# Opening of layer 0: interleaving the two halves of the pool input projection, a split across DMA queues, and a new PSUM home for the first memory K/V accumulators

A Trainium2 kernel in Tile, reviewed for correctness before it was run.

## The reference

~~~python
import jax, jax.numpy as jnp
from jax import lax
import numpy as np
D_MODEL = 1024
BATCH = 1
SEQ = 256
DEPTH = 2
N_MIXERS = 2
MEM_LEN = 256
HEAD_DIM = 64
MEM_HEADS = 4
MEM_WIDTH = MEM_HEADS * HEAD_DIM
TOK_WIDTH = D_MODEL - MEM_WIDTH
MOBA_HEADS = TOK_WIDTH // HEAD_DIM
MOBA_BLOCK = 256
MOBA_TOPK = 3
Q_CHUNK = 128
POOL_WINDOWS = (2, 4, 8, 16)
POOL_GROUPS = len(POOL_WINDOWS)
POOL_GROUP_WIDTH = TOK_WIDTH // POOL_GROUPS
D_FF = 4 * D_MODEL
ROPE_THETA = 10000.0
EPS = 1e-6
NEG = -1e30
N_POOL_LAYERS = (DEPTH + 1) // 2
N_MOBA_LAYERS = DEPTH // 2
kernel_name = "hybrid_pool_moba_memxattn_trunk"
def rms_norm(x, g):
    xf = x.astype(jnp.float32)
    y = xf * lax.rsqrt(jnp.mean(xf * xf, axis=-1, keepdims=True) + EPS)
    return (y * g.astype(jnp.float32)).astype(x.dtype)
def rope_tables(seq_len):
    pos = jnp.arange(seq_len, dtype=jnp.float32)
    inv = ROPE_THETA ** (-jnp.arange(0, HEAD_DIM, 2, dtype=jnp.float32) / HEAD_DIM)
    ang = pos[:, None] * inv[None, :]
    return jnp.cos(ang), jnp.sin(ang)
def apply_rope(x, cos, sin):
    x1, x2 = jnp.split(x, 2, axis=-1)
    c = cos.astype(x.dtype)
    s = sin.astype(x.dtype)
    return jnp.concatenate([x1 * c - x2 * s, x2 * c + x1 * s], axis=-1)
def causal_window_mean(u, w):
    S = u.shape[1]
    c = jnp.cumsum(u.astype(jnp.float32), axis=1)
    c = jnp.pad(c, ((0, 0), (1, 0), (0, 0)))
    hi = c[:, 1:]
    lo = jnp.pad(c[:, :S + 1 - w], ((0, 0), (w - 1, 0), (0, 0)))
    cnt = jnp.minimum(jnp.arange(S) + 1, w).astype(jnp.float32)[None, :, None]
    return (hi - lo) / cnt
def pool_mixer(u, w_group, scale):
    B, S, _ = u.shape
    ug = u.reshape(B, S, POOL_GROUPS, POOL_GROUP_WIDTH)
    pooled = jnp.stack([causal_window_mean(ug[:, :, g], w) for g, w in enumerate(POOL_WINDOWS)], axis=2)
    d = (pooled - ug.astype(jnp.float32)).astype(u.dtype)
    y = jnp.einsum('bsgc,gcd->bsgd', d, w_group)
    return y.reshape(B, S, TOK_WIDTH) * scale
def moba_mixer(qkv, q_gain, k_gain, cos, sin):
    B, S, _ = qkv.shape
    q, k, v = jnp.split(qkv, 3, axis=-1)
    def heads(t):
        return t.reshape(B, S, MOBA_HEADS, HEAD_DIM).transpose(0, 2, 1, 3)
    q = apply_rope(rms_norm(heads(q), q_gain), cos, sin)
    k = apply_rope(rms_norm(heads(k), k_gain), cos, sin)
    v = heads(v)
    H = MOBA_HEADS
    nb = -(-S // MOBA_BLOCK)
    pad = nb * MOBA_BLOCK - S
    kb = jnp.pad(k, ((0, 0), (0, 0), (0, pad), (0, 0))).reshape(B, H, nb, MOBA_BLOCK, HEAD_DIM)
    vb = jnp.pad(v, ((0, 0), (0, 0), (0, pad), (0, 0))).reshape(B, H, nb, MOBA_BLOCK, HEAD_DIM)
    k_mean = jnp.mean(kb.astype(jnp.float32), axis=3)
    topk = min(MOBA_TOPK, nb)
    n_chunks = S // Q_CHUNK
    scale = HEAD_DIM ** -0.5
    bi = jnp.arange(B)[:, None, None, None]
    hi = jnp.arange(H)[None, :, None, None]
    block_ids = jnp.arange(nb)
    key_off = jnp.arange(MOBA_BLOCK)
    q_off = jnp.arange(Q_CHUNK)
    def chunk(ci):
        q0 = ci * Q_CHUNK
        own = q0 // MOBA_BLOCK
        qc = lax.dynamic_slice_in_dim(q, q0, Q_CHUNK, axis=2)
        g = jnp.einsum('bhcd,bhnd->bhcn', qc.astype(jnp.float32), k_mean)
        g = jnp.where(block_ids < own, g, -jnp.inf)
        _, idx = lax.top_k(g, topk)
        valid = idx < own
        k_sel = kb[bi, hi, idx]
        v_sel = vb[bi, hi, idx]
        s_sel = jnp.einsum('bhcd,bhcjkd->bhcjk', qc, k_sel).astype(jnp.float32) * scale
        s_sel = jnp.where(valid[..., None], s_sel, NEG)
        k_own = lax.dynamic_index_in_dim(kb, own, axis=2, keepdims=False)
        v_own = lax.dynamic_index_in_dim(vb, own, axis=2, keepdims=False)
        s_own = jnp.einsum('bhcd,bhkd->bhck', qc, k_own).astype(jnp.float32) * scale
        qpos = q0 + q_off
        kpos = own * MOBA_BLOCK + key_off
        s_own = jnp.where(kpos[None, :] <= qpos[:, None], s_own, NEG)
        s = jnp.concatenate([s_sel.reshape(B, H, Q_CHUNK, topk * MOBA_BLOCK), s_own], axis=-1)
        p = jax.nn.softmax(s, axis=-1).astype(v.dtype)
        p_sel = p[..., :topk * MOBA_BLOCK].reshape(B, H, Q_CHUNK, topk, MOBA_BLOCK)
        p_own = p[..., topk * MOBA_BLOCK:]
        return (jnp.einsum('bhcjk,bhcjkd->bhcd', p_sel, v_sel)
                + jnp.einsum('bhck,bhkd->bhcd', p_own, v_own))
    out = lax.map(chunk, jnp.arange(n_chunks))
    out = jnp.transpose(out, (1, 2, 0, 3, 4)).reshape(B, H, S, HEAD_DIM)
    return out.transpose(0, 2, 1, 3).reshape(B, S, TOK_WIDTH)
def mem_cross_attention(qm, mem_n, w_mem_kv, q_gain, k_gain):
    B, S, _ = qm.shape
    M = mem_n.shape[1]
    k, v = jnp.split(mem_n @ w_mem_kv, 2, axis=-1)
    q = rms_norm(qm.reshape(B, S, MEM_HEADS, HEAD_DIM), q_gain)
    k = rms_norm(k.reshape(B, M, MEM_HEADS, HEAD_DIM), k_gain)
    v = v.reshape(B, M, MEM_HEADS, HEAD_DIM)
    s = jnp.einsum('bshd,bmhd->bhsm', q, k).astype(jnp.float32) * (HEAD_DIM ** -0.5)
    p = jax.nn.softmax(s, axis=-1).astype(v.dtype)
    o = jnp.einsum('bhsm,bmhd->bshd', p, v)
    return o.reshape(B, S, MEM_WIDTH)
def setup_inputs(seed: int = 0) -> dict:
    key = jax.random.key(seed)
    ks = jax.random.split(key, 20)
    f32 = jnp.float32
    def w(k, shape, fan_in):
        return jax.random.normal(k, shape, f32) * (fan_in ** -0.5)
    def gain(k, shape):
        return 1.0 + 0.1 * jax.random.normal(k, shape, f32)
    return {
        "x": jax.random.normal(ks[0], (BATCH, SEQ, D_MODEL), f32),
        "mem": jax.random.normal(ks[1], (BATCH, MEM_LEN, D_MODEL), f32),
        "g_mix": gain(ks[2], (DEPTH, D_MODEL)),
        "g_mem": gain(ks[3], (DEPTH, D_MODEL)),
        "g_mlp": gain(ks[4], (DEPTH, D_MODEL)),
        "w_in_pool": w(ks[5], (N_POOL_LAYERS, D_MODEL, TOK_WIDTH + MEM_WIDTH), D_MODEL),
        "w_pool_group": w(ks[6], (N_POOL_LAYERS, POOL_GROUPS, POOL_GROUP_WIDTH, POOL_GROUP_WIDTH), POOL_GROUP_WIDTH),
        "pool_scale": gain(ks[7], (N_POOL_LAYERS, TOK_WIDTH)),
        "w_in_moba": w(ks[8], (N_MOBA_LAYERS, D_MODEL, 3 * TOK_WIDTH + MEM_WIDTH), D_MODEL),
        "moba_q_gain": gain(ks[9], (N_MOBA_LAYERS, HEAD_DIM)),
        "moba_k_gain": gain(ks[10], (N_MOBA_LAYERS, HEAD_DIM)),
        "w_mem_kv": w(ks[11], (DEPTH, D_MODEL, 2 * MEM_WIDTH), D_MODEL),
        "mem_q_gain": gain(ks[12], (DEPTH, HEAD_DIM)),
        "mem_k_gain": gain(ks[13], (DEPTH, HEAD_DIM)),
        "w_out": w(ks[14], (DEPTH, TOK_WIDTH + MEM_WIDTH, D_MODEL), TOK_WIDTH + MEM_WIDTH),
        "w_ff1": w(ks[15], (DEPTH, D_MODEL, D_FF), D_MODEL),
        "w_ff2": w(ks[16], (DEPTH, D_FF, D_MODEL), D_FF),
    }
def reference(x, mem, g_mix, g_mem, g_mlp, w_in_pool, w_pool_group, pool_scale,
              w_in_moba, moba_q_gain, moba_k_gain, w_mem_kv, mem_q_gain, mem_k_gain,
              w_out, w_ff1, w_ff2):
    S = x.shape[1]
    cos, sin = rope_tables(S)
    for i in range(DEPTH):
        j = i // N_MIXERS
        u = rms_norm(x, g_mix[i])
        mem_n = rms_norm(mem, g_mem[i])
        if i % N_MIXERS == 0:
            h = u @ w_in_pool[j]
            tok = pool_mixer(h[..., :TOK_WIDTH], w_pool_group[j], pool_scale[j])
            qm = h[..., TOK_WIDTH:]
        else:
            h = u @ w_in_moba[j]
            tok = moba_mixer(h[..., :3 * TOK_WIDTH], moba_q_gain[j], moba_k_gain[j], cos, sin)
            qm = h[..., 3 * TOK_WIDTH:]
        mo = mem_cross_attention(qm, mem_n, w_mem_kv[i], mem_q_gain[i], mem_k_gain[i])
        x = x + jnp.concatenate([tok, mo], axis=-1) @ w_out[i]
        u = rms_norm(x, g_mlp[i])
        x = x + jnp.square(jax.nn.relu(u @ w_ff1[i])) @ w_ff2[i]
    return x
_drawn_inputs = setup_inputs
def setup_inputs(seed=0):
    import zlib
    import numpy as np
    out = dict(_drawn_inputs(seed))
    spreads = {}
    factors = {'g_mem': 7.018,
     'moba_q_gain': 6.211,
     'moba_k_gain': 6.181,
     'mem_q_gain': 8.0,
     'mem_k_gain': 8.0}
    for name, (base, spread) in spreads.items():
        noise = np.random.default_rng([zlib.crc32(name.encode()), seed]).standard_normal(out[name].shape)
        drawn = base * np.exp(spread * noise) if base else spread * noise
        out[name] = __import__('jax').numpy.asarray(drawn.astype(out[name].dtype))
    for name, factor in factors.items():
        out[name] = (out[name] * factor).astype(out[name].dtype)
    return out
~~~

## The kernel before

This version passed the check below.

~~~python
from contextlib import ExitStack, nullcontext
import numpy as np
import concourse.bass as bass
import concourse.tile as tile
from concourse import mybir
from concourse._compat import with_exitstack
from concourse.masks import make_identity
F32 = mybir.dt.float32
F32R = mybir.dt.float32r
BF16 = mybir.dt.bfloat16
AF = mybir.ActivationFunctionType
ALU = mybir.AluOpType
AX = mybir.AxisListType
PSUM = bass.MemoryType.PSUM
P = 128
D = 1024
S = 256
HD = 64
TOK = 768
MEMW = 256
NKC = D // P
EPS = 1e-6
NEG = -1e30
WINDOWS = (2, 4, 8, 16)
GMIX, GMEM, GMLP = 0, 16, 32
PSC = 48
MQG, MKG = 54, 56
QG, KG = 58, 122
NSMALL = 186
NWARM = 8
LAG = 2
PLAN = {'x': 6, 'q': 5, 'bw': 7, 'pool': 5, 'mem0': (1, 3, 6, 6),
        'mem1': (7, 8), 'tok0': (5, 6), 'tok1': (0, 6), 'tok2': (6, 8), 'out2': 8,
        'bands': ((0, 2), (1, 1), (3, 5), (4, 4)), 'group': (2, 0, 4), 'outs': (0, 4),
        'wout0': (2, 4, 5, 6, 0, 1, 7, 3), 'wout1': (6, 7, 0, 2, 1, 4, 3, 5)}
B0 = P + 16
POOL_PAIRS = [(ci, co) for co in range(6) for ci in range(6)
              if (ci * P) // 192 <= (co * P + P - 1) // 192
              and (co * P) // 192 <= (ci * P + P - 1) // 192
              and ((ci * P) // 192 in ((co * P) // 192, (co * P + P - 1) // 192)
                   or (ci * P + P - 1) // 192 in ((co * P) // 192, (co * P + P - 1) // 192))]
@with_exitstack
def trunk(ctx: ExitStack, tc: tile.TileContext, x, mem, x_t, mem_t, small, bands, rope, mask,
          w_in_pool, w_pool_pad, w_in_moba, w_mem_kv, w_out, w_ff1, w_ff2, out):
    nc = tc.nc
    cp = ctx.enter_context(tc.tile_pool(name="cp", bufs=1))
    rawp = ctx.enter_context(tc.tile_pool(name="rawp", bufs=7))
    wp = ctx.enter_context(tc.tile_pool(name="wp", bufs=16))
    tp = ctx.enter_context(tc.tile_pool(name="tp", bufs=2))
    st = ctx.enter_context(tc.tile_pool(name="st", bufs=2))
    accp = ctx.enter_context(tc.tile_pool(name="accp", bufs=4, space=PSUM))
    psp = ctx.enter_context(tc.tile_pool(name="psp", bufs=4, space=PSUM))
    uid = [0]
    def nm(s):
        uid[0] += 1
        return f"{s}_{uid[0]}"
    def psum(name="ps"):
        return psp.tile([P, 512], F32, tag="ps", name=nm(name))
    def accum():
        return accp.tile([P, 512], F32, tag="acc", name=nm("acc"))
    xr = cp.tile([P, 2, D], F32, tag="xr", name="xr")
    x_v = x.rearrange("(b p) d -> p b d", p=P)
    sm = cp.tile([P, NSMALL], F32, tag="sm", name="sm")
    mhalf = cp.tile([P, 16], F32, tag="mhalf", name="mhalf")
    nc.vector.memset(mhalf, -0.5)
    warm = cp.tile([P, 512], BF16, tag="warm", name="warm")
    nc.vector.memset(warm, 0.0)
    touch = cp.tile([P, 1], F32, tag="touch", name="touch")
    nc.scalar.activation(touch, mhalf[:, :1], AF.Exp)
    wps = psum("warm")
    for _ in range(NWARM):
        nc.tensor.matmul(wps, warm[:, :P], warm, start=True, stop=True)
    ident = cp.tile([P, P], F32, tag="ident", name="ident")
    make_identity(nc, ident)
    def load_raw(src):
        n = src.shape[1]
        k = src.shape[0] // P
        r = rawp.tile([P, k, n], F32, tag="raw", name=nm("raw"))
        nc.sync.dma_start(r, src.rearrange("(k p) n -> p k n", p=P))
        return r
    last_hi = [None]
    def split(raw, g=None):
        n = raw.shape[-1]
        hi = wp.tile([P, n], F32R, tag="hi", name=nm("hi"))
        lo = wp.tile([P, n], F32R, tag="lo", name=nm("lo"))
        if g is None:
            nc.scalar.activation(hi, raw, AF.Copy)
            nc.vector.tensor_tensor(lo, raw, hi.bitcast(F32), op=ALU.subtract)
        else:
            last_hi[0] = nc.scalar.activation(hi, raw, AF.Copy, scale=g)
            nc.vector.scalar_tensor_tensor(lo, raw, g, hi.bitcast(F32), op0=ALU.mult, op1=ALU.subtract)
        return hi, lo
    def mm3(o, a, b, start, stop):
        nc.tensor.matmul(o, a[0], b[0], start=start, stop=False)
        nc.tensor.matmul(o, a[0], b[1], start=False, stop=False)
        nc.tensor.matmul(o, a[1], b[0], start=False, stop=stop)
    def evac_split(ps, hi, lo, g=None):
        if g is None:
            last_hi[0] = nc.scalar.activation(hi, ps, AF.Copy)
            nc.vector.tensor_tensor(lo, ps, hi.bitcast(F32), op=ALU.subtract)
        else:
            nc.scalar.activation(hi, ps, AF.Copy, scale=g)
            nc.vector.scalar_tensor_tensor(lo, ps, g, hi.bitcast(F32), op0=ALU.mult, op1=ALU.subtract)
    def transpose4(src, ncol, hi, lo):
        for c0 in range(0, ncol, 4):
            n = min(4, ncol - c0)
            ps = psum("transpose4")
            for c in range(n):
                nc.tensor.transpose(ps[:, c * P:(c + 1) * P], src[:, (c0 + c) * P:(c0 + c + 1) * P], ident)
            v = ps[:, :n * P].rearrange("p (c t) -> p c t", c=n)
            evac_split(v, hi[:, c0:c0 + n, :], lo[:, c0:c0 + n, :])
    def big_t(name):
        return (tp.tile([P, NKC, S], F32R, tag="thi", name=nm(name)),
                tp.tile([P, NKC, S], F32R, tag="tlo", name=nm(name)))
    def residual_t(b, h, t):
        transpose4(xr[:, b, h * 512:(h + 1) * 512], 4, t[0][:, 4 * h:4 * h + 4, b * P:(b + 1) * P],
                   t[1][:, 4 * h:4 * h + 4, b * P:(b + 1) * P])
    def norm_stats(src, name, after=None):
        junk = st.tile([P, D], BF16, tag="junk", name=nm("junk"), bufs=1)
        m = st.tile([P, 1], F32, tag="m_" + name, name=nm("m"))
        ms = st.tile([P, 1], F32, tag="ms_" + name, name=nm("ms"))
        with tc.issue_after(after.ins) if after is not None else nullcontext():
            nc.scalar.activation(junk, src, AF.Square, scale=1.0 / 32.0, accum_out=m)
        nc.vector.tensor_scalar_add(ms, m, EPS)
        return ms
    def rsqrt(src, name):
        n = src.shape[1]
        r = st.tile([P, n], F32, tag="r_" + name, name=nm("r"))
        nc.gpsimd.tensor_tensor(r, src, mhalf[:, :n], op=ALU.pow)
        return r
    def scaled(src, f, name):
        t = st.tile([P, 1], F32, tag="s_" + name, name=nm("s"))
        nc.vector.tensor_scalar_mul(t, src, f)
        return t
    def blk(t, b, c):
        return t[0][:, c, b * P:(b + 1) * P], t[1][:, c, b * P:(b + 1) * P]
    def head_sums(z, nh):
        sq = st.tile([P, 512], F32, tag="sq", name=nm("sq"), bufs=1)
        nc.scalar.activation(sq[:, :nh * HD], z, AF.Square)
        ss = st.tile([P, nh], F32, tag="ss", name=nm("ss"))
        nc.vector.tensor_reduce(ss, sq[:, :nh * HD].rearrange("p (h d) -> p h d", d=HD), axis=AX.X, op=ALU.add)
        return ss
    def head_r(z, nh, eps64, name, ss=None):
        ss = head_sums(z, nh) if ss is None else ss
        t = st.tile([P, nh], F32, tag="sst", name=nm("sst"))
        nc.vector.tensor_scalar_add(t, ss, eps64)
        return rsqrt(t, name)
    def heads(ap):
        return ap.rearrange("p (h d) -> p h d", d=HD)
    def bcast(r, nh):
        return r.unsqueeze(2).to_broadcast([P, nh, HD])
    def in_chunk(t, w, c0, gcol, c1=None, hooks=()):
        a = [accum(), accum()]
        for q in range(4):
            if c1 is None:
                raw = load_raw(w[q * 256:(q + 1) * 256, c0:c0 + 512])
            else:
                raw = rawp.tile([P, 2, 512], F32, tag="raw", name=nm("raw"))
                for i, c in enumerate((c0, c1)):
                    nc.sync.dma_start(raw[:, :, i * 256:(i + 1) * 256],
                                      w[q * 256:(q + 1) * 256, c:c + 256].rearrange("(k p) n -> p k n", p=P))
            for j in range(2):
                k = 2 * q + j
                for at, fn in hooks:
                    if at == k:
                        fn()
                p = split(raw[:, j, :], sm[:, gcol + k:gcol + k + 1])
                for b in range(2):
                    mm3(a[b], blk(t, b, k), p, k == 0, k == NKC - 1)
        return a
    def after_chunk(hooks):
        for at, fn in hooks:
            if at >= NKC:
                fn()
    mkp = ctx.enter_context(tc.tile_pool(name="mkp", bufs=1))
    def mem_kv_mm(l, hooks=()):
        return in_chunk(memT, w_mem_kv[l], 0, GMEM + 8 * l, hooks=hooks)
    def mem_kv_norm(a):
        kn = []
        for b in range(2):
            r = head_r(a[b][:, :MEMW], 4, mem_e64[b], f"mk{b}")
            kn.append(st.tile([P, MEMW], F32, tag="kn", name=nm("kn")))
            nc.vector.tensor_tensor(heads(kn[b]), heads(a[b][:, :MEMW]), bcast(r, 4), op=ALU.mult)
        return kn
    def mem_kv_finish(l, a, kn, pool):
        hi = pool.tile([P, 2, S], F32R, tag="mkh", name=nm("mkh"))
        lo = pool.tile([P, 2, S], F32R, tag="mkl", name=nm("mkl"))
        v = pool.tile([P, 2, MEMW], F32, tag="mv", name=nm("mv"))
        ps = psum("mem_kv_finish")
        def block(b):
            nc.scalar.activation(v[:, b, :], a[b][:, MEMW:], AF.Copy, scale=mem_r[b])
            for c in range(2):
                nc.tensor.transpose(ps[:, c * S + b * P:c * S + b * P + P], kn[b][:, c * P:(c + 1) * P], ident)
        def end():
            evac_split(ps.rearrange("p (c t) -> p c t", c=2), hi, lo, mgain[l])
            return hi, lo, v
        return [lambda: block(0), lambda: block(1), end]
    def mem_q(a, b, qT):
        q = st.tile([P, MEMW], F32, tag="mq", name=nm("mq"))
        nc.scalar.activation(q, a, AF.Copy)
        ss = head_sums(a, 4)
        ps = psum("mem_q")
        for c in range(2):
            nc.tensor.transpose(ps[:, c * P:(c + 1) * P], q[:, c * P:(c + 1) * P], ident)
        evac_split(ps[:, :2 * P].rearrange("p (c t) -> p c t", c=2),
                   qT[0][:, :, b * P:(b + 1) * P], qT[1][:, :, b * P:(b + 1) * P])
        return ss
    pend = []
    def later(fn):
        pend.append(fn)
        while len(pend) > LAG:
            pend.pop(0)()
    def flush():
        while pend:
            pend.pop(0)()
    def exp_t(pool, entries, p, nbuf, put):
        tot = sum(e[1] for e in entries)
        sums = st.tile([P, len(entries)], F32, tag="sums", name=nm("sums"), bufs=4)
        o = 0
        for i, (src, n, sc, nb) in enumerate(entries):
            nc.scalar.activation(p[:, o:o + n], src, AF.Exp, bias=nb, scale=sc, accum_out=sums[:, i:i + 1])
            o += n
        n = len(entries)
        inv = st.tile([P, n], F32, tag="inv", name=nm("inv"), bufs=4)
        nc.vector.reciprocal(inv, sums)
        o = 0
        for i, e in enumerate(entries):
            nc.vector.tensor_scalar_mul(p[:, o:o + e[1]], p[:, o:o + e[1]], inv[:, i:i + 1])
            o += e[1]
        def back():
            ps = psum("exp_t")
            for c in range(tot // P):
                nc.tensor.transpose(ps[:, c * P:(c + 1) * P], p[:, c * P:(c + 1) * P], ident)
            if tot == 512:
                pT = pool.tile([P, 512], F32, tag="pT", name=nm("pT"), bufs=nbuf)
            else:
                pT = pool.tile([P, 256], F32, tag="pTs", name=nm("pT"), bufs=6)
            nc.scalar.activation(pT[:, :tot], ps[:, :tot], AF.Copy)
            put(pT)
        later(back)
    def mem_scores(b, j, mq, mk, a, pool, nbuf, put):
        ps = psum("mem_scores")
        rr = slice(j * HD, j * HD + HD)
        for c in range(2):
            mm3(ps[:, c * S:(c + 1) * S],
                (mq[0][rr, c, b * P:(b + 1) * P], mq[1][rr, c, b * P:(b + 1) * P]),
                (mk[0][rr, c, :], mk[1][rr, c, :]), True, True)
        mx = st.tile([P, 2], F32, tag="mx", name=nm("mx"), bufs=4)
        nc.vector.tensor_reduce(mx, ps.rearrange("p (h n) -> p h n", h=2), axis=AX.X, op=ALU.max)
        nb = st.tile([P, 2], F32, tag="nb", name=nm("nb"), bufs=4)
        nc.vector.scalar_tensor_tensor(nb, mx, -1.0, a[:, j:j + 3:2], op0=ALU.mult, op1=ALU.mult)
        p = pool.tile([P, 512], F32, tag="s", name=nm("s"), bufs=nbuf[0])
        exp_t(pool, [(ps[:, c * S:(c + 1) * S], S, a[:, 2 * c + j:2 * c + j + 1], nb[:, c:c + 1])
                     for c in range(2)], p, nbuf[1], put)
    def av_out(cat, c0, srcs):
        o = psum("av_out")
        for h in (0, 2):
            for b in range(2):
                cs = slice((h // 2) * S + b * P, (h // 2) * S + b * P + P)
                n = len(srcs[h][b])
                for i in range(n):
                    for j in range(2):
                        pT, vv = srcs[h + j][b][i]
                        nc.tensor.matmul(o[j * HD:j * HD + HD, cs], vv, pT, start=i == 0, stop=i == n - 1)
        evac_split(o.rearrange("p (c t) -> p c t", c=2), cat[0][:, c0:c0 + 2, :], cat[1][:, c0:c0 + 2, :])
    def mem_heads(cat, mq, mk, a, pool, nbuf):
        got = {}
        def scores(b):
            for j in range(2):
                mem_scores(b, j, mq, mk[:2], a[b], pool, nbuf, lambda t, k=(b, j): got.__setitem__(k, t))
        def gather():
            av_out(cat, 6, [[[(got[b, h % 2][:, (h // 2) * S + kb * P:(h // 2) * S + (kb + 1) * P],
                               mk[2][:, kb, h * HD:(h + 1) * HD]) for kb in range(2)]
                             for b in range(2)] for h in range(4)])
        return [lambda: scores(0), lambda: scores(1), lambda: later(gather)]
    def wout_rows(l, k, xacc, catT, gcol=None):
        raw = load_raw(w_out[l][k * P:(k + 1) * P, :])
        g = None if gcol is None else sm[:, gcol:gcol + 1]
        ps_ = [split(raw[:, 0, h * 512:(h + 1) * 512], g) for h in range(2)]
        return ps_
    def wout_phase(l, order, catT, gcol):
        a = [[accum(), accum()], [accum(), accum()]]
        tail = []
        for i, k in enumerate(order):
            pieces = wout_rows(l, k, a, catT, gcol + k if gcol is not None and k < 6 else None)
            if i < 4:
                for b in range(2):
                    for h in range(2):
                        mm3(a[b][h], blk(catT, b, k), pieces[h], i == 0, False)
            else:
                tail.append((k, pieces))
        for h in range(2):
            for b in range(2):
                for i, (k, pieces) in enumerate(tail):
                    mm3(a[b][h], blk(catT, b, k), pieces[h], False, i == 3)
                yield b, h, a[b][h]
    def after_mix(accs, t):
        for b, h, a in accs:
            s = xr[:, b, h * 512:(h + 1) * 512]
            nc.vector.tensor_tensor(s, a, s, op=ALU.add)
            residual_t(b, h, t)
    def mlp_stats():
        e2 = []
        for b in range(2):
            ms = norm_stats(xr[:, b, :], f"mlp{b}")
            r2 = st.tile([P, 1], F32, tag=f"r2{b}", name=nm("r2"))
            nc.vector.reciprocal(r2, ms)
            e2.append(r2)
        return e2
    def mlp(l, t, hp, finish):
        acc = []
        def square(z, hh, hl):
            n = z.shape[1]
            r = hp.tile([P, 512], F32, tag="r", name=nm("r"), bufs=2)
            nc.scalar.activation(r[:, :n], z, AF.Relu)
            nc.scalar.activation(hh, r[:, :n], AF.Square)
            h = hp.tile([P, 512], F32, tag="h", name=nm("h"), bufs=2)
            nc.vector.scalar_tensor_tensor(h[:, :n], z, 0.0, r[:, :n], op0=ALU.max, op1=ALU.mult)
            nc.vector.tensor_tensor(hl, h[:, :n], hh.bitcast(F32), op=ALU.subtract)
        def ff1(g):
            pieces = []
            for q in range(4):
                raw = load_raw(w_ff1[l][q * 256:(q + 1) * 256, g * 512:(g + 1) * 512])
                for j in range(2):
                    k = 2 * q + j
                    pieces.append(split(raw[:, j, :], sm[:, GMLP + 8 * l + k:GMLP + 8 * l + k + 1]))
            def step(o, n, k):
                pc = pieces[k]
                mm3(o, (pc[0][:, n * P:(n + 1) * P], pc[1][:, n * P:(n + 1) * P]),
                    (t[0][:, k, :], t[1][:, k, :]), k == 0, k == NKC - 1)
            res = [(hp.tile([P, 512], F32R, tag="hh", name=nm("hh"), bufs=4),
                    hp.tile([P, 512], F32R, tag="hl", name=nm("hl"), bufs=4)) for _ in range(2)]
            if g == 0:
                z = [accum() for _ in range(4)]
                for k0 in (0, 4):
                    for n in range(4):
                        for k in range(k0, k0 + 4):
                            step(z[n][:, :S], n, k)
                for n in range(4):
                    c = slice((n % 2) * S, (n % 2) * S + S)
                    square(z[n][:, :S], res[n // 2][0][:, c], res[n // 2][1][:, c])
                return res
            for i in range(2):
                z = psum("step")
                for n in (2 * i, 2 * i + 1):
                    for k in range(NKC):
                        step(z[:, (n % 2) * S:(n % 2) * S + S], n, k)
                square(z, *res[i])
            return res
        def ff2(g, hs):
            last = g == 7
            if g == 0:
                acc.extend([[accum(), accum()], [accum(), accum()]])
            held = []
            def go(b, h, f, pieces):
                hh, hl = hs[f // 2]
                o = (f % 2) * S + b * P
                mm3(acc[b][h], (hh[:, o:o + P], hl[:, o:o + P]), pieces[h], g == 0 and f == 0, last and f == 3)
            for f in range(4):
                raw = load_raw(w_ff2[l][g * 512 + f * P:g * 512 + (f + 1) * P, :])
                held.append([split(raw[:, 0, h * 512:(h + 1) * 512]) for h in range(2)])
                if not last:
                    for b in range(2):
                        for h in range(2):
                            go(b, h, f, held[f])
            if last:
                for h in range(2):
                    for b in range(2):
                        for f in range(4):
                            go(b, h, f, held[f])
                        finish(b, h, acc[b][h])
        prev = ff1(0)
        r2.extend(mlp_stats())
        for g in range(1, 8):
            cur = ff1(g)
            ff2(g - 1, prev)
            prev = cur
        ff2(7, prev)
    xT = big_t("xT")
    x_ms, x_r, x_e64 = [None, None], [None, None], [None, None]
    def mix_stats(b, after=None):
        ms = norm_stats(xr[:, b, :], f"mix{b}", after)
        x_ms[b] = ms
        x_r[b] = rsqrt(ms, f"mix{b}")
        x_e64[b] = scaled(ms, 64.0 * EPS, f"mix{b}")
    with tc.tile_pool(name="l0", bufs=1) as lp:
        memT = (lp.tile([P, NKC, S], F32R, tag="mth", name="mth"),
                lp.tile([P, NKC, S], F32R, tag="mtl", name="mtl"))
        def split_t(src, k, t):
            evac_split(src, t[0][:, k:k + 2, :], t[1][:, k:k + 2, :])
        def load_t(src, k):
            r = rawp.tile([P, 2, S], F32, tag="raw", name=nm("raw"))
            nc.sync.dma_start(r, src[:, k:k + 2, :])
            return r
        aB = [accum(), accum()]
        for k in range(0, NKC, 2):
            if k == 0:
                xt = rawp.tile([P, 2, S], F32, tag="raw", name=nm("raw"))
                raws = []
                for j in range(2):
                    nc.sync.dma_start(xt[:, j, :], x_t[:, j, :])
                    raws.append(load_raw(w_in_pool[0][j * P:(j + 1) * P, 512:1024])[:, 0, :])
                    if j == 0:
                        nc.sync.dma_start(sm[:, :16], small[:, :16])
                    evac_split(xt[:, j, :], xT[0][:, j, :], xT[1][:, j, :])
            else:
                xt = load_t(x_t, k)
                r = load_raw(w_in_pool[0][k * P:(k + 2) * P, 512:1024])
                raws = [r[:, 0, :], r[:, 1, :]]
                if k == 4:
                    nc.sync.dma_start(sm[:, 16:], small[:, 16:])
                split_t(xt, k, xT)
            for j in range(2):
                p = split(raws[j], sm[:, GMIX + k + j:GMIX + k + j + 1])
                for b in range(2):
                    mm3(aB[b], blk(xT, b, k + j), p, k + j == 0, k + j == NKC - 1)
        mq = (lp.tile([P, 2, S], F32R, tag="mqh", name="mqh0"), lp.tile([P, 2, S], F32R, tag="mql", name="mql0"))
        mss = []
        rows0 = lp.tile([P, 4, S], F32R, tag="bw0", name="bw0")
        rows1 = lp.tile([P, 4, P + 16], F32R, tag="bw1", name="bw1")
        nc.gpsimd.memset(rows0[:, :, B0:].bitcast(F32), 0.0)
        bw = rows0, rows1
        def load_bands():
            for r, o in ((rows0, 0), (rows1, B0)):
                raw = rawp.tile([P, 4, 144], F32, tag="raw", name=nm("raw"))
                nc.sync.dma_start(raw, bands[:, :, o:o + 144])
                nc.vector.tensor_copy(r[:, :, :144], raw)
        def load_x():
            for b in range(2):
                nc.sync.dma_start(xr[:, b, :], x_v[:, b, :])
        def queries():
            mss.extend(mem_q(aB[b][:, 256:], b, mq) for b in range(2))
        hooks = [(PLAN['x'], load_x), (PLAN['q'], queries), (PLAN['bw'], load_bands)]
        aA = in_chunk(xT, w_in_pool[0], 0, GMIX, hooks=hooks)
        after_chunk(hooks)
        for b in range(2):
            mix_stats(b)
        for k in range(0, NKC, 2):
            split_t(load_t(mem_t, k), k, memT)
        hhi = lp.tile([P, 2, TOK], F32R, tag="hhi", name="hhi")
        hlo = lp.tile([P, 2, TOK], F32R, tag="hlo", name="hlo")
        for b in range(2):
            evac_split(aB[b][:, :256], hhi[:, b, 512:], hlo[:, b, 512:], x_r[b])
        mqa = [head_r(None, 4, x_e64[b], f"mq{b}", mss[b]) for b in range(2)]
        cat = big_t("cat")
        dhi, dlo = big_t("d")
        def band(o, w, n, c):
            cs = slice(c * P, (c + 1) * P)
            r0, r1, flo = bw[0][:, w:w + n, :], bw[1][:, w:w + n, :P], bw[1][:, w:w + n, P:]
            nc.tensor.matmul(o, hhi[:, 0, cs], r0, start=True, stop=False)
            nc.tensor.matmul(o, hlo[:, 0, cs], r0, start=False, stop=False)
            nc.tensor.matmul(o[:, :, :16], hhi[:, 0, cs], flo, start=False, stop=False)
            nc.tensor.matmul(o[:, :, P:], hhi[:, 1, cs], r1, start=False, stop=False)
            nc.tensor.matmul(o[:, :, P:], hlo[:, 1, cs], r1, start=False, stop=True)
        def band_pair(c0, c1):
            ps = psum("band")
            o = ps.rearrange("p (c t) -> p c t", c=2)
            if c0 == c1:
                band(o, c0 * P // 192, 2, c0)
            else:
                band(o[:, :1, :], c0 * P // 192, 1, c0)
                band(o[:, 1:, :], c1 * P // 192, 1, c1)
            if c0 != c1:
                st_ = c1 - c0
                evac_split(o, dhi[:, c0:c1 + 1:st_, :], dlo[:, c0:c1 + 1:st_, :])
            else:
                for j in range(2):
                    rr = slice(j * HD, (j + 1) * HD)
                    evac_split(ps[rr, j * S:(j + 1) * S], dhi[rr, c0, :], dlo[rr, c0, :])
        def group_pair(co):
            ps = psum("group")
            for j in range(2):
                cis = [ci for ci, c in POOL_PAIRS if c == co + j]
                for i, ci in enumerate(cis):
                    mm3(ps[:, j * S:(j + 1) * S], wpool[(ci, co + j)], (dhi[:, ci, :], dlo[:, ci, :]),
                        i == 0, i == len(cis) - 1)
            evac_split(ps.rearrange("p (c t) -> p c t", c=2), cat[0][:, co:co + 2, :], cat[1][:, co:co + 2, :])
        wpool = {}
        mid_hi = []
        def pooling():
            for b in range(2):
                evac_split(aA[b], hhi[:, b, :512], hlo[:, b, :512], x_r[b])
            for i in range(4):
                n = min(4, 14 - 4 * i)
                raw = rawp.tile([P, n * P], F32, tag="raw", name=nm("raw"))
                nc.sync.dma_start(raw, w_pool_pad[:, i * 512:i * 512 + n * P])
                wph, wpl = split(raw)
                for j in range(n):
                    wpool[POOL_PAIRS[4 * i + j]] = (wph[:, j * P:(j + 1) * P], wpl[:, j * P:(j + 1) * P])
            for c0, c1 in PLAN['bands']:
                band_pair(c0, c1)
            for co in PLAN['group']:
                group_pair(co)
            mid_hi.append(last_hi[0])
        mgain = []
        for l in range(2):
            g = cp.tile([P, 1], F32, tag=f"mg{l}", name=f"mg{l}")
            nc.vector.scalar_tensor_tensor(g, sm[:, MQG + l:MQG + l + 1], 8.0, sm[:, MKG + l:MKG + l + 1],
                                           op0=ALU.mult, op1=ALU.mult)
            mgain.append(g)
        aK = mem_kv_mm(0, [(PLAN['pool'], pooling)])
        mem_r, mem_e64 = [], []
        after = mid_hi[0]
        for b in range(2):
            raw = load_raw(mem[b * P:(b + 1) * P, :])
            ms = norm_stats(raw[:, 0, :], f"mem{b}", after)
            mem_r.append(rsqrt(ms, f"mem{b}"))
            mem_e64.append(scaled(ms, 64.0 * EPS, f"mem{b}"))
        kn = mem_kv_norm(aK)
        steps = []
        def mem_keys(i):
            if i == 0:
                steps.extend(mem_kv_finish(0, aK, kn, lp))
            steps[i]()
            if i == 1:
                steps.extend(mem_heads(cat, mq, steps[2](), mqa, lp, (2, 4)))
        aK1 = mem_kv_mm(1, list(zip(PLAN['mem0'], [lambda: mem_keys(0), lambda: mem_keys(1),
                                                   lambda: steps[3](), lambda: steps[4]()])))
        steps[5]()
        flush()
        steps = mem_kv_finish(1, aK1, mem_kv_norm(aK1), mkp)
        mk1 = [step() for step in steps][2]
        x1T = big_t("x1T")
        after_mix(wout_phase(0, PLAN['wout0'], cat, PSC), x1T)
    x2T = big_t("x2T")
    r2 = []
    def finish0(b, h, a):
        s = xr[:, b, h * 512:(h + 1) * 512]
        nc.vector.scalar_tensor_tensor(s, a, r2[b], s, op0=ALU.mult, op1=ALU.add)
        residual_t(b, h, x2T)
        if h:
            mix_stats(b)
    with tc.tile_pool(name="m0", bufs=2) as hp:
        mlp(0, x1T, hp, finish0)
    with tc.tile_pool(name="l1", bufs=1) as lp:
        rp = lp.tile([P, 2, 2, 32], F32, tag="rp", name="rp")
        nc.sync.dma_start(rp, rope)
        mk = lp.tile([P, S], F32, tag="mk", name="mk")
        nc.sync.dma_start(mk, mask)
        tcs = lp.tile([P, 2, 2, 2, HD], F32, tag="tcs", name="tcs")
        for i, (gc, f) in enumerate(((QG, 1.0), (KG, 8.0))):
            for b in range(2):
                cc, ss = rp[:, b, 0, :], rp[:, b, 1, :]
                g1, g2 = sm[:, gc:gc + 32], sm[:, gc + 32:gc + 64]
                for j, (g, src, sg) in enumerate(((g1, cc, f), (g2, cc, f), (g2, ss, -f), (g1, ss, f))):
                    nc.vector.scalar_tensor_tensor(tcs[:, b, j // 2, i, (j % 2) * 32:(j % 2) * 32 + 32],
                                                   g, sg, src, op0=ALU.mult, op1=ALU.mult)
        qkT = lp.tile([P, 12, S], F32, tag="qkT", name="qkT")
        v = lp.tile([P, 2, TOK], F32, tag="v", name="v")
        qkr = {}
        def qk_evac(a, b, i):
            r = head_r(a, 8, x_e64[b], f"qk{i}{b}")
            qkr[i, b] = r
            t1 = lp.tile([P, 512], F32, tag="t1", name=nm("t1"))
            t2 = lp.tile([P, 512], F32, tag="t2", name=nm("t2"))
            rot = lp.tile([P, 512], F32, tag="rot", name=nm("rot"), bufs=2)
            z, y1, y2 = (u.rearrange("p (s h d) -> p s h d", s=2, d=HD) for u in (a, t1, t2))
            nc.vector.tensor_tensor(y1, z, tcs[:, b, 0, :, :].unsqueeze(2).to_broadcast([P, 2, 4, HD]), op=ALU.mult)
            for o in (0, 32):
                tb = tcs[:, b, 1, :, o:o + 32].unsqueeze(2).to_broadcast([P, 2, 4, 32])
                nc.vector.tensor_tensor(y2[:, :, :, o:o + 32], z[:, :, :, 32 - o:64 - o], tb, op=ALU.mult)
            nc.vector.tensor_tensor(rot, t1, t2, op=ALU.add)
            nc.vector.tensor_tensor(heads(rot[:, 256:]), heads(rot[:, 256:]), bcast(r[:, 4:], 4), op=ALU.mult)
            ps = psum("qk_evac")
            for c in range(4):
                nc.tensor.transpose(ps[:, c * P:(c + 1) * P], rot[:, c * P:(c + 1) * P], ident)
            nc.scalar.activation(qkT[:, 4 * i:4 * i + 4, b * P:(b + 1) * P],
                                 ps.rearrange("p (c t) -> p c t", c=4), AF.Copy)
        pTs = [{}, {}]
        def tok_scores(b, h0):
            nk = P * (b + 1)
            ps = [psum("tok_scores") for _ in range(2)]
            for h in range(4):
                rr = slice((h % 2) * HD, (h % 2) * HD + HD)
                c = h0 + h // 2
                nc.tensor.matmul(ps[h % 2][:, (h // 2) * nk:(h // 2) * nk + nk], qkT[rr, c, b * P:(b + 1) * P],
                                 qkT[rr, c + 2, :nk], start=True, stop=True)
            for j in range(2):
                tok_probs(b, h0 + j, ps[j], nk, qkr[h0 // 4, b][:, j:j + 3])
        def tok_probs(b, h0, ps, nk, qr):
            s = lp.tile([P, 512], F32, tag="s", name=nm("s"), bufs=3)
            mx = st.tile([P, 2], F32, tag="mx", name=nm("mx"), bufs=4)
            for j in range(2):
                o = slice(j * nk, (j + 1) * nk)
                nc.vector.tensor_tensor_reduce(s[:, o], ps[:, o], mk[:, S - nk:], scale=1.0, scalar=-3.0e38,
                                               op0=ALU.add, op1=ALU.max, accum_out=mx[:, j:j + 1])
            nb = st.tile([P, 2], F32, tag="nb", name=nm("nb"), bufs=4)
            nc.vector.scalar_tensor_tensor(nb, mx, -1.0, qr[:, 0:3:2], op0=ALU.mult, op1=ALU.mult)
            def put(pT):
                for j in range(2):
                    pTs[b][h0 + 2 * j] = [pT[:, j * nk + kb * P:j * nk + (kb + 1) * P] for kb in range(b + 1)]
            exp_t(lp, [(s[:, j * nk:(j + 1) * nk], nk, qr[:, 2 * j:2 * j + 1], nb[:, j:j + 1]) for j in range(2)],
                  s, 6, put)
        cat = big_t("cat")
        a = in_chunk(x2T, w_in_moba[0], 2048, GMIX + 8)
        mq = (lp.tile([P, 2, S], F32R, tag="pT", name="mqh1", bufs=6), lp.tile([P, 2, S], F32R, tag="pT", name="mql1", bufs=6))
        mqa = []
        for b in range(2):
            mqa.append(head_r(None, 4, x_e64[b], f"mq{b}", mem_q(a[b][:, 256:], b, mq)))
            nc.scalar.activation(v[:, b, 512:], a[b][:, :256], AF.Copy, scale=x_r[b])
        def tok_out(h0):
            av_out(cat, h0 // 2, [[[(pTs[b][h][kb], v[:, kb, h * HD:(h + 1) * HD]) for kb in range(b + 1)]
                                   for b in range(2)] for h in range(h0, h0 + 4)])
        def head_scores(h0):
            return [lambda: tok_scores(0, h0), lambda: tok_scores(1, h0)]
        def qk_chunk(i, hooks=()):
            a = in_chunk(x2T, w_in_moba[0], 256 * i, GMIX + 8, c1=768 + 256 * i, hooks=hooks)
            for b in range(2):
                qk_evac(a[b], b, i)
            after_chunk(hooks)
        steps = mem_heads(cat, mq, mk1, mqa, lp, (3, 6))
        qk_chunk(0, list(zip(PLAN['mem1'], steps)))
        steps[2]()
        for i in (1, 2):
            qk_chunk(i, list(zip(PLAN[f'tok{i - 1}'], head_scores(4 * i - 4))))
        hooks = list(zip(PLAN['tok2'], head_scores(8))) + [(PLAN['out2'], lambda: (later(lambda: tok_out(8)), flush()))]
        a = in_chunk(x2T, w_in_moba[0], 1536, GMIX + 8, hooks=hooks)
        for b in range(2):
            nc.scalar.activation(v[:, b, :512], a[b], AF.Copy, scale=x_r[b])
        after_chunk(hooks)
        for h0 in PLAN['outs']:
            tok_out(h0)
        x3T = big_t("x3T")
        after_mix(wout_phase(1, PLAN['wout1'], cat, None), x3T)
    with tc.tile_pool(name="m1", bufs=2) as hp:
        r2 = []
        def finish1(b, h, a):
            o = hp.tile([P, 512], F32, tag="o", name=nm("o"), bufs=2)
            nc.vector.scalar_tensor_tensor(o, a, r2[b], xr[:, b, h * 512:(h + 1) * 512], op0=ALU.mult, op1=ALU.add)
            nc.sync.dma_start(out[b * P:(b + 1) * P, h * 512:(h + 1) * 512], o)
        mlp(1, x3T, hp, finish1)
def _short(m):
    return (m.astype(np.float32).view(np.uint32) + np.uint32(0x800) & np.uint32(0xFFFFF000)).view(np.float32)
def _bands():
    t = np.arange(S)
    rows0, rows1, flo = np.zeros((P, 4, B0), np.float32), np.zeros((P, 4, P), np.float32), np.zeros((P, 4, 16), np.float32)
    for i, w in enumerate(WINDOWS):
        m = ((t[:, None] <= t[None, :]) & (t[:, None] > t[None, :] - w)) / np.minimum(t + 1, w)[None, :] - np.eye(S)
        rows0[:, i] = _short(m[:P, :B0])
        flo[:, i] = _short((m[:P, :B0] - rows0[:, i])[:, :16])
        rows1[:, i] = m[P:, P:]
    return np.concatenate([rows0, rows1, flo], axis=2)
def _rope():
    pos = np.arange(S, dtype=np.float32)
    inv = np.float32(10000.0) ** (-np.arange(0, HD, 2, dtype=np.float32) / np.float32(HD))
    ang = pos[:, None] * inv[None, :].astype(np.float32)
    t = np.stack([np.cos(ang), np.sin(ang)], axis=1).astype(np.float32)
    return np.ascontiguousarray(t.reshape(2, P, 2, 32).transpose(1, 0, 2, 3))
def _mask():
    m = np.zeros((P, S), np.float32)
    m[:, P:] = np.where(np.arange(P)[None, :] <= np.arange(P)[:, None], 0.0, NEG)
    return m
def _small(i):
    s = np.zeros((P, NSMALL), np.float32)
    for c, n in ((GMIX, "g_mix"), (GMEM, "g_mem"), (GMLP, "g_mlp")):
        s[:, c:c + 16] = i[n].reshape(2 * NKC, P).T
    s[:, PSC:PSC + 6] = i["pool_scale"].reshape(6, P).T
    for c, n in ((MQG, "mem_q_gain"), (MKG, "mem_k_gain")):
        s[:64, c:c + 2] = i[n].T
        s[64:, c:c + 2] = i[n].T
    s[:, QG:QG + HD] = i["moba_q_gain"].reshape(1, HD)
    s[:, KG:KG + HD] = i["moba_k_gain"].reshape(1, HD)
    return s
def _transposed(a):
    return np.ascontiguousarray(a.reshape(S, NKC, P).transpose(2, 1, 0))
def _pool_pad(w):
    full = np.zeros((TOK, TOK), np.float32)
    for g in range(4):
        full[g * 192:(g + 1) * 192, g * 192:(g + 1) * 192] = w[0, g]
    return np.concatenate([full[ci * P:(ci + 1) * P, co * P:(co + 1) * P] for ci, co in POOL_PAIRS], axis=1)
def kernel(**inputs):
    import concourse.bacc as _bacc
    from concourse.bass_utils import run_bass_kernel_spmd as _run
    i = {k: np.asarray(v) for k, v in inputs.items()}
    ins = {
        "x": i["x"].reshape(S, D), "mem": i["mem"].reshape(S, D),
        "x_t": _transposed(i["x"]), "mem_t": _transposed(i["mem"]), "small": _small(i), "bands": _bands(),
        "rope": _rope(), "mask": _mask(), "w_in_pool": i["w_in_pool"], "w_pool_pad": _pool_pad(i["w_pool_group"]),
        "w_in_moba": i["w_in_moba"], "w_mem_kv": i["w_mem_kv"], "w_out": i["w_out"],
        "w_ff1": i["w_ff1"], "w_ff2": i["w_ff2"],
    }
    nc = _bacc.Bacc("TRN2", target_bir_lowering=False, num_devices=1)
    arrays, args = {}, []
    for name, a in ins.items():
        a = np.ascontiguousarray(a)
        arrays[f"in_{name}_dram"] = a
        args.append(nc.dram_tensor(f"in_{name}_dram", a.shape, mybir.dt.from_np(a.dtype), kind="ExternalInput").ap())
    args.append(nc.dram_tensor("out_0_dram", (S, D), F32, kind="ExternalOutput").ap())
    with tile.TileContext(nc) as tc:
        trunk(tc, *args)
    r = _run(nc, [arrays], core_ids=[0])
    return r.results[0]["out_0_dram"].reshape(1, S, D)
~~~

## The change

The opening projection is restructured so that each row block of `w_in_pool` from k=2 on arrives in one DMA carrying both column halves. The `aB` half is multiplied at once, and the `aA` half follows `LAG_A` steps later, so the tensor engine has twice the work per arriving block while the kernel is limited by loads. The first weight block and the first gains are issued from the scalar queue to start earlier. The layer-0 memory K/V accumulators move to the `ps` pool so that they need not wait for the projection accumulators to drain.

~~~diff
--- before.py
+++ after.py
@@ -28,9 +28,10 @@
 QG, KG = 58, 122
 NSMALL = 186
 NWARM = 8
 LAG = 2
-PLAN = {'x': 6, 'q': 5, 'bw': 7, 'pool': 5, 'mem0': (1, 3, 6, 6),
+LAG_A = 2
+PLAN = {'pool': 5, 'mem0': (1, 3, 6, 6),
         'mem1': (7, 8), 'tok0': (5, 6), 'tok1': (0, 6), 'tok2': (6, 8), 'out2': 8,
         'bands': ((0, 2), (1, 1), (3, 5), (4, 4)), 'group': (2, 0, 4), 'outs': (0, 4),
         'wout0': (2, 4, 5, 6, 0, 1, 7, 3), 'wout1': (6, 7, 0, 2, 1, 4, 3, 5)}
 B0 = P + 16
@@ -148,10 +149,10 @@
     def heads(ap):
         return ap.rearrange("p (h d) -> p h d", d=HD)
     def bcast(r, nh):
         return r.unsqueeze(2).to_broadcast([P, nh, HD])
-    def in_chunk(t, w, c0, gcol, c1=None, hooks=()):
-        a = [accum(), accum()]
+    def in_chunk(t, w, c0, gcol, c1=None, hooks=(), a=None):
+        a = [accum(), accum()] if a is None else a
         for q in range(4):
             if c1 is None:
                 raw = load_raw(w[q * 256:(q + 1) * 256, c0:c0 + 512])
             else:
@@ -172,10 +173,10 @@
         for at, fn in hooks:
             if at >= NKC:
                 fn()
     mkp = ctx.enter_context(tc.tile_pool(name="mkp", bufs=1))
-    def mem_kv_mm(l, hooks=()):
-        return in_chunk(memT, w_mem_kv[l], 0, GMEM + 8 * l, hooks=hooks)
+    def mem_kv_mm(l, hooks=(), a=None):
+        return in_chunk(memT, w_mem_kv[l], 0, GMEM + 8 * l, hooks=hooks, a=a)
     def mem_kv_norm(a):
         kn = []
         for b in range(2):
             r = head_r(a[b][:, :MEMW], 4, mem_e64[b], f"mk{b}")
@@ -391,30 +392,42 @@
         def load_t(src, k):
             r = rawp.tile([P, 2, S], F32, tag="raw", name=nm("raw"))
             nc.sync.dma_start(r, src[:, k:k + 2, :])
             return r
-        aB = [accum(), accum()]
-        for k in range(0, NKC, 2):
-            if k == 0:
+        aB, aA = [accum(), accum()], [accum(), accum()]
+        wraw = {}
+        def fetch(k):
+            w = w_in_pool[0]
+            if k < 2:
                 xt = rawp.tile([P, 2, S], F32, tag="raw", name=nm("raw"))
-                raws = []
+                nc.sync.dma_start(xt[:, 0, :], x_t[:, k, :])
+                r = rawp.tile([P, 2, 512], F32, tag="raw", name=nm("raw"))
+                q = nc.scalar if k == 0 else nc.sync
+                q.dma_start(r[:, 1, :], w[k * P:(k + 1) * P, 512:1024])
+                if k == 0:
+                    nc.scalar.dma_start(sm[:, :16], small[:, :16])
+                evac_split(xt[:, 0, :], xT[0][:, k, :], xT[1][:, k, :])
+            else:
+                if k % 2 == 0:
+                    xt = load_t(x_t, k)
+                    split_t(xt, k, xT)
+                r = rawp.tile([P, 2, 512], F32, tag="raw", name=nm("raw"))
+                nc.sync.dma_start(r, w[k * P:(k + 1) * P, :].rearrange("p (h n) -> p h n", h=2))
+            wraw[k] = r
+        def half(a, k, h):
+            p = split(wraw[k][:, h, :], sm[:, GMIX + k:GMIX + k + 1])
+            for b in range(2):
+                mm3(a[b], blk(xT, b, k), p, k == 0, k == NKC - 1)
+        for k in range(NKC):
+            fetch(k)
+            if k == 1:
                 for j in range(2):
-                    nc.sync.dma_start(xt[:, j, :], x_t[:, j, :])
-                    raws.append(load_raw(w_in_pool[0][j * P:(j + 1) * P, 512:1024])[:, 0, :])
-                    if j == 0:
-                        nc.sync.dma_start(sm[:, :16], small[:, :16])
-                    evac_split(xt[:, j, :], xT[0][:, j, :], xT[1][:, j, :])
-            else:
-                xt = load_t(x_t, k)
-                r = load_raw(w_in_pool[0][k * P:(k + 2) * P, 512:1024])
-                raws = [r[:, 0, :], r[:, 1, :]]
-                if k == 4:
-                    nc.sync.dma_start(sm[:, 16:], small[:, 16:])
-                split_t(xt, k, xT)
-            for j in range(2):
-                p = split(raws[j], sm[:, GMIX + k + j:GMIX + k + j + 1])
-                for b in range(2):
-                    mm3(aB[b], blk(xT, b, k + j), p, k + j == 0, k + j == NKC - 1)
+                    nc.sync.dma_start(wraw[j][:, 0, :], w_in_pool[0][j * P:(j + 1) * P, :512])
+            if k == 2:
+                nc.sync.dma_start(sm[:, 16:], small[:, 16:])
+            half(aB, k, 1)
+            if k >= LAG_A:
+                half(aA, k - LAG_A, 0)
         mq = (lp.tile([P, 2, S], F32R, tag="mqh", name="mqh0"), lp.tile([P, 2, S], F32R, tag="mql", name="mql0"))
         mss = []
         rows0 = lp.tile([P, 4, S], F32R, tag="bw0", name="bw0")
         rows1 = lp.tile([P, 4, P + 16], F32R, tag="bw1", name="bw1")
@@ -429,11 +442,13 @@
             for b in range(2):
                 nc.sync.dma_start(xr[:, b, :], x_v[:, b, :])
         def queries():
             mss.extend(mem_q(aB[b][:, 256:], b, mq) for b in range(2))
-        hooks = [(PLAN['x'], load_x), (PLAN['q'], queries), (PLAN['bw'], load_bands)]
-        aA = in_chunk(xT, w_in_pool[0], 0, GMIX, hooks=hooks)
-        after_chunk(hooks)
+        load_x()
+        half(aA, NKC - 2, 0)
+        queries()
+        half(aA, NKC - 1, 0)
+        load_bands()
         for b in range(2):
             mix_stats(b)
         for k in range(0, NKC, 2):
             split_t(load_t(mem_t, k), k, memT)
@@ -497,9 +512,9 @@
             g = cp.tile([P, 1], F32, tag=f"mg{l}", name=f"mg{l}")
             nc.vector.scalar_tensor_tensor(g, sm[:, MQG + l:MQG + l + 1], 8.0, sm[:, MKG + l:MKG + l + 1],
                                            op0=ALU.mult, op1=ALU.mult)
             mgain.append(g)
-        aK = mem_kv_mm(0, [(PLAN['pool'], pooling)])
+        aK = mem_kv_mm(0, [(PLAN['pool'], pooling)], [psum("kv"), psum("kv")])
         mem_r, mem_e64 = [], []
         after = mid_hi[0]
         for b in range(2):
             raw = load_raw(mem[b * P:(b + 1) * P, :])
~~~

## The check

The check is the build for the chip, then a run in the instruction-level simulator with its race detector on. The run must end, and the outputs must be finite and agree with the reference within bounds. The ways it can end:

A. it passes
B. a data race: two accesses to the same memory (SBUF, PSUM or DRAM) that nothing orders, a PSUM bank conflict among them
C. a semaphore race: a wait that different increments can meet, or an increment or clear that is not ordered with a wait and can change what the wait sees
D. deadlock or hang: instructions wait on each other for ever, whether the build finds the cycle, the simulator stops, or the run times out
E. NaN or inf turns up in an output or on the way
F. wrong values: finite, but they differ from the reference by more than the check allows
G. a read of memory that was never written or still holds another tile's data, or an access out of bounds
H. the build refuses the kernel: no space, an operand or instruction that the hardware rules do not allow, or a check of the builder such as low-precision accumulation
I. the chip stops the program with an error

## The review, before the run

**PSUM slots (least trust).** `accp` has 4 banks, and `aB, aA = [accum(), accum()], [accum(), accum()]` takes all of them. The next `accum()` users are the two tiles of `mem_kv_mm(1)`. They wait for `aB`, whose readers are `mem_q` and `evac_split(aB[b][:, :256], ...)`. Those need only `x_r`, which comes from `load_x` and `mix_stats`, and nothing later on the tensor engine. `aA` drains in `pooling`.

`psp` has 4 banks, and `[psum("kv"), psum("kv")]` holds two of them from k=0 of the first K/V chunk.
- They are held until `block(0)` and `block(1)` of `mem_kv_finish(0, ...)`, at k=1 and k=3 of the second chunk.
- `pooling` runs at k=5 of the first chunk and opens four band tiles and three group tiles while kv is live. Each is filled, evacuated and finished before the next is needed, so the two spare slots suffice. Slots come from a free pool, so the long-lived kv tiles do not block a rotation.
- `mem_kv_finish` adds one tile, making three live. The second chunk's matmuls use `accp`.
- `scores(0)` opens its tiles at k=6, after both kv tiles have been read for the last time.
- The two `mem_q` tiles precede kv and are freed by their own `evac_split`.

No cycle was found.

**Accumulation groups.** Each `[P, 512]` F32 tile fills one bank. The Trainium skill's PSUM page says a starting matmul clears written bits over its whole bank. `aB`, `aA`, the kv tiles and the band tiles are in separate banks, so interleaving open groups is harmless.
- `half(aB, k, 1)` covers k=0..7.
- `half(aA, k - LAG_A, 0)` covers 0..5, and the two trailing calls cover 6 and 7. Start is at 0, stop is at 7, and each step appears once.

**Raw slots (7).** First writes run xt0, r0, xt1, r1, xt2, r2, r3, xt4, r4, r5, xt6, r6, r7.
- xt tiles are freed by their split. r0 is freed at k=2, r1 at k=3, and so on.
- r4 can take a slot freed by xt0 or xt1, so no load waits on work behind it.
- In `pooling`, four raws join the K/V raw still in use, as before.

**Partial writes.** For k<2, `r[:, 1, :]` is loaded first and read by `half(aB, k, 1)`. `wraw[j][:, 0, :]` is loaded after `fetch(1)` and first read by `half(aA, 0, 0)` at k=2. Only `xt[:, 0, :]` is written and read there. No unwritten bytes are read.

**Layout.** `"p (h n) -> p h n", h=2` on 1024 columns gives h=0 as 0:512 and h=1 as 512:1024, matching `aA` and `aB`. For even k≥2, `split_t` fills xT blocks k and k+1 before either is used.

**Gains.** `sm[:, :16]` is issued in `fetch(0)` before the first `split`. `sm[:, 16:]` is issued at k=2, and its first readers are `mgain` and the K/V chunk.

**Two issuing queues.** The scalar and sync DMAs write disjoint regions, and Tile waits on each completion. The skill's DMA page gives no ordering between such DMAs, and none is relied on. Plain copies are legal from ACT.

**xT and slot reuse.** `d` is written first and takes the second `thi`/`tlo` slot. `cat` waits for xT, whose last reader is `half(aA, NKC - 1, 0)`, ahead of `pooling`.

**Other names.** The removed keys `'x'`, `'q'` and `'bw'` have no users left. `queries` sees the layer-0 `mq`. `mid_hi` is filled at k=5 of the first K/V chunk, before `after = mid_hi[0]`.

**Space and numerics.** No new tag is added, the largest raw tile is still 4 KiB per partition, and PSUM stays at 4+4 banks. The operands and k order of each sum are unchanged.

Chances: A 88%, B 2%, C 1%, D 4%, E 1%, F 1%, G 1%, H 2%, I 0%.

Forecast: A

## The result

The version passed the check. It also gave the right result on a Trainium2 chip.

## Which parts matter

Each of these was run through the same check:

- the change without its part at lines 501 to 501 (from `aK = mem_kv_mm(0, [(PLAN['pool'], pooling)])`) of the kernel before: passed the check

## Why

**Raw slots and the sync queue.** Thirteen tiles share seven `raw` slots in the opening loop.
- In code order they are xt0, r0, xt1, r1, xt2, r2, r3, xt4, r4, r5, xt6, r6, r7, where the number is the `k` of the `fetch`.
- The first seven fill the pool. The next three can take the slots of xt0, xt1 and xt2, which are free once their own `evac_split` or `split_t` has read them.
- xt4 comes free the same way. The eleventh and twelfth tiles can take its slot and that of r0.
- r0 is free only after `half(aA, 0, 0)`, which reads `wraw[0][:, 0, :]`. That lower half is loaded on the sync queue at `if k == 1`, ahead of every load that could want the slot.

Had the lower-half loads been placed behind a load that waits for r0's slot, the queue could have waited on a transfer behind itself, unless Tile reordered the loads (not run).

**The lagged half.** The loop runs `half(aA, k - LAG_A, 0)` for k=2..7, which covers blocks 0 to 5. The trailing calls `half(aA, NKC - 2, 0)` and `half(aA, NKC - 1, 0)` cover 6 and 7, and the last one carries the stop. The two trailing calls are fixed, while `LAG_A` is a constant. With `LAG_A = 3`, block 5 would never be added and `aA` would come out finite but wrong (not run).

**Open groups.** `aB` and `aA` accumulate at the same time. Each is a `[P, 512]` F32 tile, which fills one PSUM bank, so the start at block 0 of one sum cannot disturb another. `queries()` reads `aB` while the last `aA` block may run, again in other banks. Tiles packed two to a bank would have let one start reset the other's written bits (not run).

**`ps` slots.** The first-chunk K/V tiles hold two of four from k=0 of that chunk. `pooling` follows at k=5 with seven tiles, each evacuated by its own code before the next needs more than the two free slots. The K/V tiles are last read in `block(0)` and `block(1)`, at k=1 and k=3 of the second chunk. The score tiles come at k=6. Four tiles held that long would have left the band tiles, earlier in code, waiting for drains that come later (not run).

**`acc` slots.** `aB, aA` fill the pool. The second K/V chunk is the next user. Both drains, `evac_split(aB[b][:, :256], ...)` and the `aA` loop in `pooling`, come earlier in code.

**What the left-out part decides.** With the first K/V accumulators back in `accp`, the version passes too. There they can reuse the slots of `aB`, drained before `mem_kv_mm(0, ...)`, and the second pair those of `aA`, drained inside the first chunk. So `psum("kv")` is not what makes the kernel pass, and both placements pass the check.

**Smaller places.**
- `"p (h n) -> p h n"` with `h=2` puts columns 0 to 511 at h=0, as `half(aA, ..., 0)` expects.
- `sm[:, :16]` is loaded before the first `split`.
- Each `half` uses its `hi`/`lo` pair at once, so the 16 `wp` slots are not strained.

**Not settled.** The interleaving and the move of two loads to the scalar queue were not tried apart from the rest. The runs shown give no timings, so any gain in speed is open.

## On a chip

The version also gave the right result on a Trainium2 chip, so the simulator pass is backed by a chip run here. One right result does not cover every relative timing of the scalar and sync transfers. The Trainium skill's page "DMA: Bandwidth & Descriptors" says DMAs from different issuing engines share the same 16 DMA engines with no order beyond the completion semaphore, so safety there rests on the waits that Tile emits.

## The review in hindsight

The forecast was right. The deciding step was the count of PSUM slots: two of four `ps` tiles pinned by `[psum("kv"), psum("kv")]`, and the remaining two set against the band and group tiles of `pooling`. The `acc` count then closed the other pool, because both drains stand before the second K/V chunk in code. The run without that line bears out the `acc` reasoning from the other side.

One step was thinner than its conclusion. "r4 can take a slot freed by xt0 or xt1, so no load waits on work behind it" proves the point for r4 only. The later loads, xt6, r6 and r7, can need the slot of r0 or r1. Those slots depend on the lower-half loads `wraw[j][:, 0, :]` on the same sync queue. They stand ahead of the waiters, so the conclusion holds. The review gave when r0 and r1 are freed and where the lower halves are loaded, but did not join the two. It also did not mention that the two trailing `half` calls match `LAG_A = 2` only.

## What to carry to other kernels

When two accumulations are interleaved with a lag, list the steps each one gets from the loop and from the epilogue, and check that the epilogue matches the lag constant. When a buffer is filled by two transfers, check that the second is issued before any load on the same queue that could wait for that buffer's slot. When accumulators move to another PSUM pool, count how long they pin its slots and how many remain for the code that runs meanwhile, then do the same for the pool they left.
